# A change to a kernel

A Trainium2 kernel in raw Bass. Each change is traced through the code before it is run; then its result is given, and at the end why.

## The inputs

From the reference program:

~~~python
D_MODEL = 1024
BATCH = 1
SEQ = 256
DEPTH = 1
DEC_BATCH = 8
DEC_SEQ = 4
PAST_LEN = 2048
PAGE_SIZE = 128
LRU_WIDTH = D_MODEL
LRU_HEADS = 16
LRU_HEAD_DIM = LRU_WIDTH // LRU_HEADS
CONV_WIDTH = 4
LRU_C = 8.0
POOL_WIDTH = D_MODEL
POOL_WINDOWS = (2, 4, 8, 16)
POOL_GROUPS = len(POOL_WINDOWS)
POOL_GROUP_DIM = POOL_WIDTH // POOL_GROUPS
POOL_BUF = max(POOL_WINDOWS) - 1
N_EXPERTS = 32
TOP_K = 4
D_EXPERT = D_MODEL
SWIGLU_LIMIT = 7.0
SWIGLU_ALPHA = 1.702
PLE_DIM = 256
EPS = 1e-6
IN_COLS = LRU_WIDTH + POOL_WIDTH + 2 * D_MODEL
kernel_name = "hybrid_rglru_pool_moe_decode_step"
~~~

The reference program's inputs, by name, type and shape:

~~~text
x_prompt: float32 [1, 256, 1024]
x_sample: float32 [8, 4, 1024]
p_prompt: float32 [1, 1, 256, 256]
p_sample: float32 [1, 8, 4, 256]
state_lru_h: float32 [1, 8, 1024]
state_conv: float32 [1, 8, 3, 1024]
state_pool: float32 [1, 8, 15, 1024]
g_mix: float32 [1, 1024]
w_in: float32 [1, 1024, 4096]
conv_w: float32 [1, 4, 1024]
conv_b: float32 [1, 1024]
w_rg_a: float32 [1, 16, 64, 64]
b_rg_a: float32 [1, 1024]
w_rg_x: float32 [1, 16, 64, 64]
b_rg_x: float32 [1, 1024]
lru_lambda: float32 [1, 1024]
pool_w: float32 [1, 4, 256, 256]
pool_scale: float32 [1, 1024]
w_proj_a: float32 [1, 1024, 1024]
w_proj_b: float32 [1, 1024, 1024]
w_out: float32 [1, 1024, 1024]
g_moe: float32 [1, 1024]
w_router: float32 [1, 1024, 32]
b_router: float32 [1, 32]
w_gate_up: float32 [1, 32, 1024, 2048]
b_gate_up: float32 [1, 32, 2048]
w_down: float32 [1, 32, 1024, 1024]
b_down: float32 [1, 32, 1024]
g_ple: float32 [1, 1024]
w_ple_gate: float32 [1, 1024, 1024]
w_ple: float32 [1, 256, 1024]
g_ple_post: float32 [1, 1024]
g_final: float32 [1024]
~~~

## The kernel

This version passes the check below. Parts that the changes do not touch are left out, as marked.

~~~python
from contextlib import ExitStack
import concourse.bass as bass
from concourse import mybir
ALU = mybir.AluOpType
ACT = mybir.ActivationFunctionType
AX = mybir.AxisListType
F32 = mybir.dt.float32
BF16 = mybir.dt.bfloat16
I32 = mybir.dt.int32
U32 = mybir.dt.uint32
P = 128
D = 1024
KC = D // P
SEQ = 256
DB, DS = 8, 4
NTOK = SEQ + DB * DS
TT = 3
ROWS = [128, 128, 32]
TAIL = 48
CONV = 4
PB = 15
PG = 4
WIN = [2, 4, 8, 16]
HIST = DB * (PB + 1 + CONV - 1)
PLE = 256
EPS = 1e-6
NE = 32
TOPK = 4
CAP = 64
PASSES = -(-NTOK // CAP)
NCH = NE * PASSES
LIMIT, ALPHA = 7.0, 1.702
XA_W = (CONV - 1) + SEQ + DB * (CONV - 1 + DS)
XC_W = XA_W - (CONV - 1)
XB_W = PB + SEQ + DB * (PB + DS)
SLOTS = 6
FRONT = [("in", 0, 0), ("in", 2, 1), ("in", 1, 2), ("in", 3, 3), ("in", 4, 4), ("in", 5, 5),
         ("in", 6, 0), ("in", 7, 1), ("b", 0, 2), ("b", 1, 3), ("a", 0, 4), ("a", 1, 5),
         ("out", 0, 0), ("out", 1, 1)]
MOE_SLOT = [2, 3, 4, 5, 0, 1]
CHUNK_BANK = {"gate": 0, "hT": 0, "xT": 1, "up": 1, "x": 2, "out": 2}
B_S, B_Y = 3, [4, 5, 6]
PAIRS = NE // 2
GATE_LOADS, SMALL_LOADS = 4, 3
GU_PIECES, PIECES = KC // 2, KC // 2 + 2
BIAS_PARTS = 3
BIAS_ROWS = BIAS_PARTS * NE
V_GMIX, V_CW, V_CB, V_BRA, V_BRX, V_LAM, V_PS, V_GMOE, V_GPLE = 0, 8, 40, 48, 56, 64, 72, 80, 88
NVEC = 96
def front_pieces():
    uses, turn = [0] * SLOTS, {}
    for w, j, s in FRONT:
        turn[(w, j)] = (s, uses[s])
        uses[s] += 1
    return turn
def z_order():
    out = []
    for p in range(4):
        out += [2 * p, 2 * p + 1, 8 + 2 * p, 9 + 2 * p]
    return out + list(range(16, 32))
def plan_psum():
    turns, uses = {}, [0] * 8
    ring, at = [0, 1, 2, 7], [0]
    def take(name, bank=None):
        if bank is None:
            bank = ring[at[0] % 4]
            at[0] += 1
        turns[name] = (bank, uses[bank])
        uses[bank] += 1
    take("vec")
    for c in range(KC):
        take(("uT", c))
    order = z_order()
    for n, c in enumerate(order):
        take(("z", c))
        if n == 0:
            for i in range(3):
                take(("hist", i), 4 + i)
        if n % 4 == 3 and n < 16:
            for i in range(4):
                take(("gate", n // 4, i), 3 + i)
# ... lines 82 to 108 left out
def plan_tail():
    names = []
    for kind in ("x2T", "pg"):
        names += [(kind, t, h) for t in range(TT) for h in range(2)]
    return {name: (n % 8, n // 8) for n, name in enumerate(names)}
def chunk_turn(kind, n):
    turn = {"gate": 0, "hT": 1, "xT": 0, "up": 1, "x": -1, "out": 2}[kind]
    return CHUNK_BANK[kind], (max(0, 2 * n + turn) if isinstance(n, int) else n * 2 + turn)
def last_product(w, j):
    if w == "in":
        return ("z", [c for c in z_order() if c // 4 == j][-1])
    return ("out", j, TT - 1) if w == "out" else (w, 4 * j + 3)
def hybrid_layer(nc, x_prompt, x_sample, p_prompt, p_sample, state_lru_h, state_conv, state_pool,
# ... lines 122 to 126 left out
    turns, bank_uses = plan_psum()
    ctx = ExitStack()
    with ctx:
        def sb(name, shape, dt=F32):
            return ctx.enter_context(nc.sbuf_tensor(name, shape, dt))
        def sem(name):
            return ctx.enter_context(nc.semaphore(name))
        ps = ctx.enter_context(nc.psum_tensor("ps", [P, 8, 512], F32))
        ring = sb("ring", [P, SLOTS, KC, 512])
        x_tok = sb("x_tok", [P, TT, D])
        u_tok = sb("u_tok", [P, TT, D])
        work = sb("work", [P, 5, KC * NTOK])
        uT, ya, yb, ga, gb = (work[:, i, :].rearrange("p (c t) -> p c t", c=KC) for i in range(5))
        ident = sb("ident", [P, P])
        before = sb("before", [P, P], BF16)
# ... lines 142 to 149 left out
        vec = sb("vec", [P, NVEC])
# ... lines 151 to 157 left out
        tail_b = sb("tail_b", [P, KC, TAIL])
        xa = sb("xa", [P, 2, 2 * XA_W])
        mixed = sb("mixed", [P, 2, NTOK])
        inv_count = sb("inv_count", [P, PB])
        stat = sb("stat", [P, 5, 4, TT])
        root_spare = sb("root_spare", [P, TT])
# ... lines 164 to 181 left out
        xb, s1, s2 = (flat_x[:, k * 2 * XB_W:(k + 1) * 2 * XB_W].rearrange("p (c w) -> p c w", c=2)
                      for k in range(3))
        raw_hist = work[:, 3, 0:D]
        raw_conv = work[:, 3, D:2 * D]
        raw_vec = work[:, 4, 0:P]
        flat_w = work[:].rearrange("p a b -> p (a b)")
        state_z = flat_w[:, 0:2 * D].rearrange("p (i d) -> p i d", i=2)
        at = KC * NTOK
        bias = flat_w[:, at:at + 3 * D]
        at += 3 * D
        state_h = flat_w[:, at:at + D]
        bias_parts = flat_w[:, at:at + 3 * D // 2].bitcast(BF16)
        at += 3 * D // 2
        g_last = flat_w[:, at:at + D]
        ple = flat_w[:, 5 * KC * NTOK - TT * D:5 * KC * NTOK].rearrange("p (t d) -> p t d", t=TT)
        g_post = gate_x[:].rearrange("p c w -> p (c w)")
        p_tok = gate_a[:].rearrange("p c w -> p (c w)")[:, 0:TT * PLE].rearrange("p (t c) -> p t c", t=TT)
        wple = poolw[:].rearrange("p a b c -> p (a b c)").rearrange("p (k c) -> p k c", k=2)
        pT = mixed
        square_row = xa[:].rearrange("p a b -> p (a b)")[:, 0:D]
        xg = flat_w[:, 0:KC * CAP].rearrange("p (c s) -> p c s", c=KC)
        gate = flat_w[:, 512:1024]
        up = flat_w[:, 1024:1536]
        sg = flat_w[:, 1536:2048]
        sel = flat_w[:, 2048:2048 + TT * CAP].rearrange("p (t s) -> p t s", s=CAP)
        hT = gate_a[:].rearrange("p c w -> p (c w)")[:, 0:KC * CAP].rearrange("p (c s) -> p c s", s=CAP)
        x_rows = gate_a[:].rearrange("p c w -> p (c w)")[:, 512:1024]
        used = poolw[:].rearrange("p a b c -> p (a b c)")
        o_pair = used[:, 0:D]
# ... lines 211 to 221 left out
        landed = [sem(f"ring_landed{s}") for s in range(SLOTS)]
        filled = [sem(f"psum_filled{b}") for b in range(8)]
        emptied = [sem(f"psum_emptied{b}") for b in range(8)]
        x_landed = [sem(f"x_landed{t}") for t in range(TT)]
        piece_landed = [sem(f"piece_landed{q}") for q in range(PIECES)]
        piece_used_up = [sem(f"piece_used_up{q}") for q in range(PIECES)]
        vec_landed = [sem(f"vec_landed{i}") for i in range(2)]
        hist_landed = sem("hist_landed")
        gates_landed = sem("gates_landed")
        small_landed = sem("small_landed")
        consts_set = sem("consts_set")
        gates_zeroed = sem("gates_zeroed")
        lam_abs = sem("lam_abs")
        lam_exp = sem("lam_exp")
        u_ready = sem("u_ready")
        xc_ready = sem("xc_ready")
        decay_ready = sem("decay_ready")
        square_ready = sem("square_ready")
        mult_ready = sem("mult_ready")
        h_scanned = sem("h_scanned")
        ya_ready = sem("ya_ready")
        mixed_ready = sem("mixed_ready")
        merged_ready = sem("merged_ready")
        x_back = sem("x_back")
# ... lines 246 to 271 left out
        dve_step = sem("dve_step")
        act_step = sem("act_step")
        pool_step = sem("pool_step")
        squares = [sem(f"squares{g}") for g in range(5)]
# ... lines 276 to 278 left out
        stat_set = sem("stat_set")
        pads_set = sem("pads_set")
        x3_ready = sem("x3_ready")
        wts_raw = sem("wts_raw")
        def tok(t):
            return slice(t * P, t * P + ROWS[t])
        def prompt_samples(buf, pad):
            return buf[:, pad:pad + SEQ], \
                buf[:, pad + SEQ:pad + SEQ + DB * (pad + DS)].rearrange("p (b w) -> p b w", b=DB)
        def quarter(q):
            rows = ring[:, MOE_SLOT[q // 2], :, :].rearrange("p a b -> p (a b)").rearrange("p (k c) -> p k c", k=4)
            return rows[:, 2 * (q % 2):2 * (q % 2) + 2, :]
        def whole_piece(q):
            return ring[:, MOE_SLOT[q], :, :].rearrange("p a b -> p (a b)")
        def column_half(name):
            t, half = (name[2], name[1]) if name[0] == "out" else (name[1], name[2])
            at = ROWS[t] * half if t == TT - 1 else 0
            return slice(at, at + ROWS[t])
        def wait_filled(eng, name):
            bank, turn = turns[name]
            eng.wait_ge(filled[bank], turn + 1)
            return bank
        def wait_read(eng, name):
            bank, turn = turns[name]
            eng.wait_ge(emptied[bank], turn + 1)
        def begin_chunk(eng, kind, n):
            bank, turn = chunk_turn(kind, n)
            eng.wait_ge(emptied[bank], turn + bank_uses[bank])
            return bank
        def chunk_filled(eng, kind, n):
            bank, turn = chunk_turn(kind, n)
            eng.wait_ge(filled[bank], turn + (bank_uses[bank] + 1))
            return bank
        def chunk_read(eng, kind, n):
            bank, turn = chunk_turn(kind, n)
            eng.wait_ge(emptied[bank], turn + (bank_uses[bank] + 1))
        def pair_bank(i):
            return B_Y[i % 3], i // 3
        tail_turns = plan_tail()
        def wait_tail_filled(eng, name):
            bank, turn = tail_turns[name]
            eng.wait_ge(t_filled[bank], turn + 1)
            return bank
        def wait_tail_read(eng, name):
            bank, turn = tail_turns[name]
            eng.wait_ge(t_emptied[bank], turn + 1)
        class Chain:
            def __init__(self, eng, s):
                self.eng, self.s, self.n = eng, s, 0
            def __call__(self, ins):
                ins.then_inc(self.s, 1)
                self.n += 1
                return self.n
            def need(self, n):
                self.eng.wait_ge(self.s, n)
            def link(self, ins):
                self.need(self(ins))
        FRONT_IN = {"in": w_in[0], "a": w_proj_a[0], "b": w_proj_b[0], "out": w_out[0]}
        vectors = [(V_GMIX, g_mix), (V_CW, conv_w), (V_CB, conv_b), (V_BRA, b_rg_a), (V_BRX, b_rg_x),
                   (V_LAM, lru_lambda), (V_PS, pool_scale), (V_GMOE, g_moe), (V_GPLE, g_ple)]
        shares = [vectors[:5], vectors[5:]]
        def load_vectors(eng, part):
            for at, v in shares[part]:
                rows = v.rearrange("a (c p) -> (a c) p", p=P) if v is not conv_w \
                    else v.rearrange("a k (c p) -> (a k c) p", p=P)
                eng.dma_start(raw_vec[at:at + rows.shape[0], :], rows).then_inc(vec_landed[part], 16)
        block = ctx.enter_context(nc.Block())
        @block.sync
        def _(sp):
            def piece(dst_slot, src):
                return sp.dma_start(ring[:, dst_slot, :, :], src.rearrange("(k p) c -> p k c", p=P))
            def front_piece_used(w, j):
                bank, turn = turns[last_product(w, j)]
                sp.wait_ge(filled[bank], turn + 1)
            for t in range(2):
                sp.dma_start(x_tok[:, t, :], x_prompt[0, P * t:P * t + P, :]).then_inc(x_landed[t], 16)
            sp.dma_start(x_tok[0:32, 2, :], x_sample.rearrange("b t d -> (b t) d")).then_inc(x_landed[2], 16)
            sp.wait_ge(gates_zeroed, 2)
            for dst, w in ((gate_a, w_rg_a), (gate_x, w_rg_x)):
                heads = w[0].rearrange("(c q) i j -> q i c j", q=2)
                for q in range(2):
                    sp.dma_start(dst[64 * q:64 * q + 64, :, 64 * q:64 * q + 64], heads[q]).then_inc(gates_landed, 16)
            for i in range(2):
                sp.wait_ge(vec_landed[i], 16 * len(shares[i]))
            holder = {}
            for w, j, s in FRONT:
                if (w, j) == ("in", 1):
                    sp.wait_ge(hist_landed, 16 * 3)
                    sp.dma_start(poolw[:], pool_w[0].rearrange("g (k p) c -> p g k c", p=P)).then_inc(small_landed, 16)
                    sp.dma_start(wrouter[:], w_router[0].rearrange("(k p) e -> p k e", p=P)).then_inc(small_landed, 16)
                    sp.dma_start(brouter[:], b_router[0:1, :].partition_broadcast(P)).then_inc(small_landed, 16)
                if s in holder:
                    front_piece_used(*holder[s])
                piece(s, FRONT_IN[w][:, 512 * j:512 * j + 512]).then_inc(landed[s], 16)
                holder[s] = (w, j)
            gu_rows = w_gate_up[0].rearrange("e k c -> (e k) c")
            dn_rows = w_down[0].rearrange("e k c -> (e k) c")
            def piece_used(q, n):
                if q == GU_PIECES - 1 or q == PIECES - 1:
                    chunk_filled(sp, "up" if q < GU_PIECES else "out", n - 1)
                else:
                    sp.wait_ge(piece_used_up[q], n)
            def expert_piece(q, e):
                if q < GU_PIECES:
                    src = gu_rows[bass.ds(e * D + 2 * P * q, 2 * P), :].rearrange("(p k) c -> p (k c)", k=2)
                else:
                    src = dn_rows[bass.ds(e * D + 4 * P * (q - GU_PIECES), 4 * P), :] \
                        .rearrange("(p k) c -> p (k c)", k=4)
                sp.dma_start(whole_piece(q), src).then_inc(piece_landed[q], 16)
            for q in range(PIECES):
                front_piece_used(*holder[MOE_SLOT[q]])
                expert_piece(q, 0)
            with sp.Fori(1, NE) as e:
                for q in range(PIECES):
                    piece_used(q, e)
                    expert_piece(q, e)
            sp.wait_ge(passes_ready, 1)
            passes = sp.value_load(passes_i[0:1, 0:1], min_val=1, max_val=PASSES)
            with sp.If(passes > 1):
# ... lines 398 to 406 left out
            for t in range(TT):
                sp.wait_ge(y_ready, t + 1)
                dst = y_prompt[0, P * t:P * t + P, :] if t < 2 else y_sample.rearrange("b t d -> (b t) d")
                sp.dma_start(dst, y_tok[0:ROWS[t], t, :]).then_inc(y_stored, 16)
            sp.wait_ge(y_stored, 16 * TT)
        @block.gpsimd
        def _(pool):
            nc.gpsimd.memset(ident[:], 0.0).then_inc(pool_step, 1)
            nc.gpsimd.memset(before[:], 1.0).then_inc(pool_step, 1)
            pool.wait_ge(pool_step, 2)
            nc.gpsimd.affine_select(out=ident[:], in_=ident[:], compare_op=ALU.not_equal, fill=1.0, base=0,
                                    pattern=[[-1, P]], channel_multiplier=1).then_inc(consts_set, 1)
            nc.gpsimd.affine_select(out=before[:], in_=before[:], compare_op=ALU.is_gt, fill=0.0, base=0,
                                    pattern=[[1, P]], channel_multiplier=-1).then_inc(consts_set, 1)
            nc.gpsimd.memset(ones[:], 1.0).then_inc(consts_set, 1)
            nc.gpsimd.iota(iota_cap[:], pattern=[[1, CAP]], base=0, channel_multiplier=0,
# ... lines 423 to 458 left out
            for dst, src in stores:
                pool.dma_start(dst, src).then_inc(state_stored, 16)
            pool.wait_ge(state_stored, 16 * (len(stores) + 1))
            wait_filled(pool, ("a", KC - 1))
            for i in range(BIAS_PARTS):
# ... lines 464 to 474 left out
        def _(pe):
            def begin(name):
                bank, turn = turns[name]
                if turn:
                    pe.wait_ge(emptied[bank], turn)
                return bank
            def turn_block(bank, col, src, rows, width=P):
                return pe.transpose(ps[0:width, bank, col:col + rows], src, ident[0:rows, 0:rows])
            def product(name, pairs, out, ready=None):
                b = begin(name)
                for k, (lhs, rhs) in enumerate(pairs):
                    if ready is not None:
                        pe.wait_ge(ready, k + 1)
                    mm = pe.matmul(out(b), lhs, rhs, start=(k == 0), stop=(k == len(pairs) - 1))
                mm.then_inc(filled[b], 1)
            def wait_piece(w, j):
                s, turn = piece_turn[(w, j)]
                pe.wait_ge(landed[s], 16 * (turn + 1))
                return s
            def channel_block(name, s, c, rhs):
                col = (c % 4) * P
                product(name, [(ring[:, s, k, col:col + P], rhs[:, k, :]) for k in range(KC)],
                        lambda b: ps[:, b, 0:NTOK])
            def column_products(kind, t, rows, weights):
                names = [("out", h, t) if kind == "out" else (kind, t, h) for h in range(2)]
                if t < TT - 1:
                    for name, w in zip(names, weights):
                        product(name, list(zip(rows, w)), lambda b: ps[0:ROWS[t], b, :],
                                merged_ready if name == ("out", 0, 0) else None)
                    return
                banks = [begin(name) for name in names]
                for k, row in enumerate(rows):
                    for name, w, b in zip(names, weights, banks):
                        mm = pe.matmul(ps[column_half(name), b, :], row, w[k], start=(k == 0),
                                       stop=(k == len(rows) - 1))
                        if k == len(rows) - 1:
                            mm.then_inc(filled[b], 1)
            pe.wait_ge(consts_set, 5)
            for i in range(2):
                pe.wait_ge(vec_landed[i], 16 * len(shares[i]))
            b = begin("vec")
            turn_block(b, 0, raw_vec[0:NVEC, :], NVEC).then_inc(filled[b], 1)
            pe.wait_ge(u_ready, TT)
            for c in range(KC):
                b = begin(("uT", c))
                for t in range(TT):
                    mm = turn_block(b, t * P, u_tok[0:ROWS[t], t, c * P:c * P + P], ROWS[t])
                mm.then_inc(filled[b], 1)
            def turn_histories():
                pe.wait_ge(hist_landed, 16 * 3)
                for i in range(3):
                    b = begin(("hist", i))
                    for c in range(3 * i, min(3 * i + 3, KC)):
                        turn_block(b, (c % 3) * HIST, raw_hist[:, c * P:c * P + P], P)
                        mm = turn_block(b, (c % 3) * HIST + P, raw_conv[0:24, c * P:c * P + P], 24)
                    mm.then_inc(filled[b], 1)
            wait_read(pe, ("uT", KC - 2))
            wait_read(pe, ("uT", KC - 1))
            seen = set()
            for n, c in enumerate(z_order()):
                s, _ = piece_turn[("in", c // 4)]
                if c // 4 not in seen:
                    wait_piece("in", c // 4)
                    seen.add(c // 4)
                channel_block(("z", c), s, c, uT)
                if n == 0:
                    turn_histories()
                if n % 4 == 3 and n < 16:
                    p = n // 4
                    if p == 0:
                        pe.wait_ge(gates_landed, 16 * GATE_LOADS)
                    pe.wait_ge(xc_ready, p + 1)
                    for i in range(4):
                        w = gate_a if i < 2 else gate_x
                        product(("gate", p, i), [(w[:, 2 * p + i % 2, :], xc[:, i % 2, :])],
                                lambda b: ps[:, b, 0:XC_W])
# ... lines 551 to 560 left out
            def turn_state(i, src):
                for h in range(2):
                    b = begin(("state", i, h))
                    for c in range(4):
                        mm = turn_block(b, c * P, src[:, 4 * h + c, :], P, TAIL)
                    mm.then_inc(filled[b], 1)
            turn_state(0, tail_a)
            turn_state(1, tail_b)
# ... lines 569 to 575 left out
            for t in range(TT):
                b = begin(("pT", t))
                for k in range(2):
                    mm = turn_block(b, k * P, p_tok[0:ROWS[t], t, k * P:k * P + P], ROWS[t])
                mm.then_inc(filled[b], 1)
            for c in range(KC):
                s = wait_piece("a", c // 4)
                channel_block(("a", c), s, c, ya)
            slots = [wait_piece("out", half) for half in range(2)]
            def turn_residual(t):
                for h in range(2):
                    wait_read(pe, ("out", h, t))
                for h in range(2):
                    b = begin(("xT", t, h))
                    for c in range(4):
                        mm = turn_block(b, c * P, x_tok[0:ROWS[t], t, (4 * h + c) * P:(4 * h + c) * P + P], ROWS[t])
                    mm.then_inc(filled[b], 1)
            def router_logits(t):
                for h in range(2):
                    wait_read(pe, ("xT", t, h))
                M = min(ROWS[t], 64)
                for r in range(0, ROWS[t], M):
                    for k in range(KC):
                        mm = pe.matmul(ps[r:r + M, b, t * NE:t * NE + NE], uT[:, k, t * P + r:t * P + r + M],
                                       wrouter[:, k, :], start=(k == 0), stop=(k == KC - 1))
                return mm
# ... lines 602 to 614 left out
            def embed(t, halves):
                if t == TT - 1:
                    column_products("ple", t, [pT[:, k, tok(t)] for k in range(2)],
                                    [[wple[:, k, 512 * h:512 * h + 512] for k in range(2)] for h in range(2)])
                    return
                for h in halves:
                    product(("ple", t, h), [(pT[:, k, tok(t)], wple[:, k, 512 * h:512 * h + 512]) for k in range(2)],
                            lambda b: ps[0:ROWS[t], b, :])
# ... lines 623 to 633 left out
            def half(g):
                return slice(g * CAP, g * CAP + CAP)
            def gather(n):
                pe.wait_ge(sel_ready, n + 1)
                b = begin_chunk(pe, "x", n)
                for t in range(TT):
                    for g in range(2):
                        mm = pe.matmul(ps[half(g), b, :], sel[:, t, :], x_tok[:, t, 512 * g:512 * g + 512],
                                       start=(t == 0), stop=(t == TT - 1))
                mm.then_inc(filled[b], 1)
            def turn_rows(kind, n, blocks):
                b = begin_chunk(pe, kind, n)
                for j, block in enumerate(blocks):
                    mm = pe.transpose(ps[:, b, j * P:j * P + P], block, ident[:])
                mm.then_inc(filled[b], 1)
# ... lines 649 to 652 left out
            def begin_sums(kind, n, pick, at):
                b = begin_chunk(pe, kind, n)
                for g in range(2):
                    pe.matmul(ps[half(g), b, :], pick[0:BIAS_ROWS, :],
                              bias_parts[0:BIAS_ROWS, at + 512 * g:at + 512 * g + 512],
                              start=True, stop=False)
# ... lines 659 to 697 left out
            with pe.Fori(0, passes) as c:
                with pe.Fori(0, PAIRS) as e2:
# ... lines 700 to 724 left out
                    for t in range(TT):
# ... lines 726 to 728 left out
                        for h in range(2):
                            bank, turn = pair_bank(2 * t + h)
                            pe.matmul(ps[column_half(("y", t, h)), bank, :], sel_wT[:, t, 0:ROWS[t]],
                                      o_pair[:, 512 * h:512 * h + 512], start=True, stop=True).then_inc(filled[bank], 1)
            def begin_tail(name):
                bank, turn = tail_turns[name]
                if turn:
                    pe.wait_ge(t_emptied[bank], turn)
                return bank
# ... lines 738 to 746 left out
            def gate_rows(k, h):
                return quarter(k // 2)[:, k % 2, 512 * h:512 * h + 512]
# ... lines 749 to 765 left out
                            mm.then_inc(t_filled[b], 1)
        @block.scalar
        def _(act):
            step = Chain(act, act_step)
            load_vectors(act, 0)
            def square_sums(g, t, src, scratch):
                nc.scalar.activation(scratch[0:ROWS[t], :], src, ACT.Square,
                                     accum_out=stat[0:ROWS[t], g, 0, t:t + 1]).then_inc(squares[g], 1)
            act.wait_ge(stat_set, 1)
            for t in range(TT):
                act.wait_ge(x_landed[t], 16)
                if t:
                    act.wait_ge(squares[0], t)
                square_sums(0, t, x_tok[0:ROWS[t], t, :], work[:, 0, 0:D])
            act.wait_ge(means[0], 1)
            nc.scalar.activation(stat[:, 0, 2, :], stat[:, 0, 1, :], ACT.Sqrt).then_inc(roots[0], 1)
            act.wait_ge(lam_abs, 1)
            nc.scalar.activation(lam[:, 2, :], lam[:, 1, :], ACT.Exp, scale=-1.0).then_inc(lam_exp, 1)
            def z_block(name, buf, pad, hist, tail_buf):
                b = wait_filled(act, name)
                main, samples = prompt_samples(buf, pad)
                nc.scalar.copy(main, ps[:, b, 0:SEQ])
                nc.scalar.copy(samples[:, :, pad:], ps[:, b, SEQ:NTOK].rearrange("p (b t) -> p b t", b=DB))
                nc.scalar.copy(samples[:, :, 0:pad], hist.rearrange("p (b t) -> p b t", b=DB))
                nc.scalar.copy(tail_buf, ps[:, b, NTOK - TAIL:NTOK]).then_inc(emptied[b], 1)
            def z_lru(p, i):
                c = 2 * p + i
                z_block(("z", c), xa[:, p % 2, i * XA_W:(i + 1) * XA_W], CONV - 1, hist_conv[:, c, :],
                        tail_a[:, c, :])
            def z_pool(p, i):
                c = 2 * p + i
                act.wait_ge(mixed_ready, p) if p else act.wait_ge(pads_set, 1)
                z_block(("z", 8 + c), xb[:, i, :], PB, hist_pool[:, c, :], tail_b[:, c, :])
            def lru_gates(p):
                if p:
                    act.wait_ge(h_scanned, p)
                for i in range(4):
# ... lines 803 to 805 left out
                    nc.scalar.activation(dst[:, i % 2, :], ps[:, b, 0:XC_W], ACT.Sigmoid,
                                         bias=vec[:, bias + c:bias + c + 1]).then_inc(emptied[b], 1)
                if p == 0:
                    act.wait_ge(lam_set, 1)
# ... lines 810 to 817 left out
            def lru_mult(p):
                act.wait_ge(square_ready, p + 1)
                nc.scalar.activation(r_.rearrange("p c w -> p (c w)"), xa[:, p % 2, 0:2 * XC_W], ACT.Sqrt) \
                    .then_inc(mult_ready, 1)
            def lru_out(p):
                act.wait_ge(h_scanned, p + 1)
                for i in range(2):
                    nc.scalar.copy(ya[:, 2 * p + i, 0:SEQ], xc[:, i, 0:SEQ])
                    last = nc.scalar.copy(ya[:, 2 * p + i, SEQ:NTOK].rearrange("p (b t) -> p b t", b=DB),
                                          xc[:, i, SEQ:XC_W].rearrange("p (b w) -> p b w", b=DB)[:, :, CONV - 1:])
                last.then_inc(ya_ready, 1)
            def pool_out(g):
                for e in range(2):
                    b = wait_filled(act, ("pool", g, e))
                    c = 2 * g + e
                    nc.scalar.activation(yb[:, c, :], ps[:, b, 0:NTOK], ACT.Identity,
                                         scale=vec[:, V_PS + c:V_PS + c + 1]).then_inc(emptied[b], 1)
            def z_gate(c):
                b = wait_filled(act, ("z", c))
                dst = ga[:, c - 16, :] if c < 24 else gb[:, c - 24, :]
                nc.scalar.activation(dst, ps[:, b, 0:NTOK], ACT.Sigmoid).then_inc(emptied[b], 1)
            for i in range(3):
                wait_read(act, ("hist", i))
# ... lines 841 to 887 left out
            def embedded(t, h):
                b = wait_filled(act, ("ple", t, h))
                nc.scalar.copy(ple[0:ROWS[t], t, 512 * h:512 * h + 512], ps[column_half(("ple", t, h)), b, :]) \
                    .then_inc(emptied[b], 1)
            for t, h in ((0, 0), (0, 1), (2, 0), (2, 1), (1, 0)):
                embedded(t, h)
            def copy_inputs(n):
                b = chunk_filled(act, "x", n)
                nc.scalar.copy(x_rows, ps[:, b, :]).then_inc(emptied[b], 1)
# ... lines 897 to 904 left out
            act.wait_ge(means[2], 1)
            nc.scalar.activation(stat[:, 2, 2, :], stat[:, 2, 1, :], ACT.Sqrt).then_inc(roots[2], 1)
            act.wait_ge(squares[1], TT)
            for t in range(TT):
                nc.scalar.copy(x2[0:ROWS[t], t, :], x_tok[0:ROWS[t], t, :]).then_inc(x1_copied, 1)
            act.wait_ge(passes_ready, 1)
            passes = act.value_load(passes_i[0:1, 0:1], min_val=1, max_val=PASSES)
            with act.Fori(0, passes) as c:
                with act.Fori(0, PAIRS) as e2:
                    m = c * PAIRS + e2
                    for i in range(2):
# ... lines 916 to 919 left out
                        if i == 1:
                            act.wait_ge(filled[B_S], m + (bank_uses[B_S] + 1))
                            nc.scalar.copy(sel_wT.rearrange("p t s -> p (t s)"), ps[:, B_S, 0:TT * P]) \
                                .then_inc(emptied[B_S], 1)
                        b = chunk_filled(act, "out", n)
                        rows = o_pair[CAP * i:CAP * i + CAP, :]
                        nc.scalar.copy(rows[:, 0:512], ps[0:CAP, b, :])
                        nc.scalar.copy(rows[:, 512:1024], ps[CAP:2 * CAP, b, :]).then_inc(emptied[b], 1)
            for t in range(TT):
                for i in range(2 * TT):
# ... lines 930 to 932 left out
                if t:
                    act.wait_ge(squares[3], t)
                square_sums(3, t, x2[0:ROWS[t], t, :], square_tail)
            act.wait_ge(means[3], 1)
            nc.scalar.activation(stat[:, 3, 2, :], stat[:, 3, 1, :], ACT.Sqrt).then_inc(roots[3], 1)
            act.wait_ge(x2_squared, 1)
            for t in range(TT):
                R = ROWS[t]
                if t:
                    act.wait_ge(x3_ready, t)
                for half in range(2):
                    b = wait_tail_filled(act, ("pg", t, half))
                    nc.scalar.activation(sig[0:R, half, :], ps[column_half(("pg", t, half)), b, :], ACT.Sigmoid,
                                         scale=stat[0:R, 3, 3, t:t + 1]).then_inc(t_emptied[b], 1)
                nc.scalar.activation(root_spare[0:R, t:t + 1], stat[0:R, 3, 3, t:t + 1], ACT.Sqrt)
                act.wait_ge(x3_ready, t + 1)
                square_sums(4, t, x2[0:R, t, :], square_tail)
                act.wait_ge(means[4], t + 1)
                nc.scalar.activation(stat[0:R, 4, 2, t:t + 1], stat[0:R, 4, 1, t:t + 1], ACT.Sqrt) \
                    .then_inc(roots[4], 1)
                if t < TT - 1:
                    nc.scalar.activation(sig_spare[0:R, t:t + 1], stat[0:R, 3, 3, t:t + 1], ACT.Sigmoid)
        @block.vector
        def _(dve):
            step = Chain(dve, dve_step)
            V = nc.vector
            V.memset(stat[:], 1.0).then_inc(stat_set, 1)
            V.memset(gate_a[:], 0.0).then_inc(gates_zeroed, 1)
            V.memset(gate_x[:], 0.0).then_inc(gates_zeroed, 1)
            V.memset(topf[:], -1.0)
            V.memset(wts[:], 1.0)
            for k in range(PB):
                V.memset(inv_count[:, k:k + 1], 1.0 / (k + 1))
            step.link(V.memset(xa[:].rearrange("p b (c w) -> p (b c) w", c=2)[:, :, 0:CONV - 1], 0.0))
            def mean(g, rows, cols):
                V.tensor_scalar(stat[0:rows, g, 1, cols], stat[0:rows, g, 0, cols], 1.0 / D, EPS,
                                ALU.mult, ALU.add).then_inc(means[g], 1)
            dve.wait_ge(squares[0], TT)
            mean(0, P, slice(0, TT))
            dve.wait_ge(roots[0], 1)
            step.link(V.reciprocal(stat[:, 0, 3, :], stat[:, 0, 2, :]))
            for t in range(TT):
                V.tensor_scalar(u_tok[0:ROWS[t], t, :], x_tok[0:ROWS[t], t, :], stat[0:ROWS[t], 0, 3, t:t + 1], None,
                                ALU.mult).then_inc(u_ready, 1)
            dve.wait_ge(u_ready, TT)
            V.memset(xb[:, :, 0:PB], 0.0).then_inc(pads_set, 1)
            b = wait_filled(dve, "vec")
            V.tensor_copy(vec[:], ps[:, b, 0:NVEC]).then_inc(emptied[b], 1)
            wait_read(dve, "vec")
            for c in range(KC):
                b = wait_filled(dve, ("uT", c))
                V.tensor_scalar(uT[:, c, :], ps[:, b, 0:NTOK], vec[:, V_GMIX + c:V_GMIX + c + 1], None,
                                ALU.mult).then_inc(emptied[b], 1)
            for i in range(BIAS_PARTS):
                rows = slice(NE * i, NE * i + NE)
                V.tensor_copy(expert_col[rows, 0:NE], ident[rows, rows])
                V.tensor_copy(expert_col[rows, NE:NE + 1], ident[rows, NE * i:NE * i + 1])
            for c in range(3):
                b = wait_filled(dve, ("hist", c))
                V.tensor_copy(hist[:, 3 * c:min(3 * c + 3, KC), :],
                              ps[:, b, 0:(min(3 * c + 3, KC) - 3 * c) * HIST].rearrange("p (c w) -> p c w", w=HIST)) \
                    .then_inc(emptied[b], 1)
            lm = vec[:, V_LAM:V_LAM + KC]
            L = [lam[:, k, :] for k in range(12)]
# ... lines 997 to 1010 left out
            V.tensor_scalar(L[6], L[11], -8.0, None, ALU.mult)
            V.tensor_scalar(L[7], L[11], 8.0, None, ALU.mult).then_inc(lam_set, 1)
            def conv(p):
                for i in range(2):
# ... lines 1015 to 1101 left out
            def turned(dst, bank, t, at):
                return V.tensor_tensor(dst, ps[:, bank, :].rearrange("p (c t) -> p c t", c=4)[:, :, 0:ROWS[t]],
                                       vec[:, at:at + 4].unsqueeze(2).to_broadcast([P, 4, ROWS[t]]), ALU.mult)
            def inverse_root(g, t):
                R = ROWS[t]
                dve.wait_ge(squares[g], t + 1)
                mean(g, R, slice(t, t + 1))
                dve.wait_ge(roots[g], t + 1)
                return V.reciprocal(stat[0:R, g, 3, t:t + 1], stat[0:R, g, 2, t:t + 1])
            def add_out(t):
                for half in range(2):
                    b = wait_filled(dve, ("out", half, t))
                    x_half = x_tok[0:ROWS[t], t, 512 * half:512 * half + 512]
                    V.tensor_tensor(x_half, x_half, ps[column_half(("out", half, t)), b, :], ALU.add) \
                        .then_inc(emptied[b], 1)
            def channels_of(t):
                for h in range(2):
                    b = wait_filled(dve, ("xT", t, h))
                    turned(uT[:, 4 * h:4 * h + 4, tok(t)], b, t, V_GMOE + 4 * h).then_inc(emptied[b], 1)
# ... lines 1121 to 1132 left out
            for t in range(TT):
                R = ROWS[t]
# ... lines 1135 to 1163 left out
            def select(n):
                for t in range(TT):
                    last = V.tensor_scalar(sel[:, t, :], iota_cap[:], slot[:, t, bass.ds(n, 1)]
                                           if not isinstance(n, int) else slot[:, t, n:n + 1],
                                           stat[:, 1, 3, t:t + 1], ALU.is_equal, ALU.mult)
                last.then_inc(sel_ready, 1)
            def pick_expert(dst, e):
                col = expert_col[0:BIAS_ROWS, bass.ds(e, 1)] if not isinstance(e, int) else expert_col[0:BIAS_ROWS, e:e + 1]
                return V.tensor_copy(dst[0:BIAS_ROWS, :], col.to_broadcast([BIAS_ROWS, CAP]))
# ... lines 1173 to 1191 left out
            def by_channel(bank):
                return ps[:, bank, :].rearrange("p (j g s) -> p g j s", j=4, g=2)
            def in_halves(buf):
                return buf.rearrange("p (g j) s -> p g j s", g=2)
            def gathered(n):
                b = chunk_filled(dve, "xT", n)
                V.tensor_tensor(in_halves(xg), by_channel(b), in_halves(xg_gain), ALU.mult).then_inc(emptied[b], 1)
# ... lines 1199 to 1205 left out
            for t in range(TT):
                R = ROWS[t]
# ... lines 1208 to 1261 left out
            for t in range(TT):
                R = ROWS[t]
# ... lines 1264 to 1275 left out
_INS = ["x_prompt", "x_sample", "p_prompt", "p_sample", "state_lru_h", "state_conv", "state_pool", "g_mix", "w_in",
# ... lines 1277 to 1279 left out
_OUTS = [(1, SEQ, D), (DB, DS, D), (1, 1, D), (1, 1, CONV - 1, D), (1, 1, PB, D),
         (1, DB, D), (1, DB, CONV - 1, D), (1, DB, PB, D)]
def kernel(**inputs):
# ... lines 1283 to 1288 left out
    for name in _INS:
        a = _np.ascontiguousarray(inputs[name])
        arrays[f"in_{name}"] = a
        args.append(nc.dram_tensor(f"in_{name}", a.shape, _mybir.dt.from_np(a.dtype), kind="ExternalInput").ap())
    for i, shape in enumerate(_OUTS):
        args.append(nc.dram_tensor(f"out_{i}", shape, F32, kind="ExternalOutput").ap())
# ... lines 1295 to 1298 left out
~~~

## The check

Each version is built for the chip and then run in the instruction-level simulator with its race detector on. The run must end, and the outputs must be finite and agree with the reference within bounds. A version can fail by a data race, a semaphore race, a deadlock, NaN or inf, wrong values, a read of memory that it has not written, or a refusal by the build. The simulator fills memory that was never written with NaN and refuses most reads of bytes that still belong to an earlier tile.

## Change 1, to the kernel above

~~~diff
--- before.py
+++ after.py
@@ -67,9 +67,13 @@
             at[0] += 1
         turns[name] = (bank, uses[bank])
         uses[bank] += 1
-    take("vec")
-    for c in range(KC):
-        take(("uT", c))
+    for c in range(KC - 1):
+        take(("uT", c), [0, 1, 2, 7, 3, 4, 5][c])
+    take("vec0", 6)
+    take("rstd", 6)
+    take(("uT", KC - 1), 0)
+    take("vec1", 6)
+    at[0] = 1
     order = z_order()
     for n, c in enumerate(order):
         take(("z", c))
@@ -198,6 +202,8 @@
         p_tok = gate_a[:].rearrange("p c w -> p (c w)")[:, 0:TT * PLE].rearrange("p (t c) -> p t c", t=TT)
         wple = poolw[:].rearrange("p a b c -> p (a b c)").rearrange("p (k c) -> p k c", k=2)
         pT = mixed
+        rstd_row, rstd_diag = mixed[:, 0, :], mixed[:, 1, :]
+        ones_f = tail_b[:].rearrange("p c w -> p (c w)")[:, 0:P]
         square_row = xa[:].rearrange("p a b -> p (a b)")[:, 0:D]
         xg = flat_w[:, 0:KC * CAP].rearrange("p (c s) -> p c s", c=KC)
         gate = flat_w[:, 512:1024]
@@ -233,7 +239,9 @@
         gates_zeroed = sem("gates_zeroed")
         lam_abs = sem("lam_abs")
         lam_exp = sem("lam_exp")
-        u_ready = sem("u_ready")
+        ones_set = sem("ones_set")
+        diag_ready = sem("diag_ready")
+        first_landed = sem("first_half_landed")
         xc_ready = sem("xc_ready")
         decay_ready = sem("decay_ready")
         square_ready = sem("square_ready")
@@ -353,15 +361,18 @@
             for t in range(2):
                 sp.dma_start(x_tok[:, t, :], x_prompt[0, P * t:P * t + P, :]).then_inc(x_landed[t], 16)
             sp.dma_start(x_tok[0:32, 2, :], x_sample.rearrange("b t d -> (b t) d")).then_inc(x_landed[2], 16)
+            def half_piece(k0):
+                rows = FRONT_IN["in"][P * k0:P * k0 + 4 * P, 0:512].rearrange("(k p) c -> p k c", p=P)
+                return sp.dma_start(ring[:, FRONT[0][2], k0:k0 + 4, :], rows)
+            half_piece(0).then_inc(first_landed, 16)
+            half_piece(4).then_inc(landed[FRONT[0][2]], 16)
+            holder = {FRONT[0][2]: FRONT[0][:2]}
             sp.wait_ge(gates_zeroed, 2)
             for dst, w in ((gate_a, w_rg_a), (gate_x, w_rg_x)):
                 heads = w[0].rearrange("(c q) i j -> q i c j", q=2)
                 for q in range(2):
                     sp.dma_start(dst[64 * q:64 * q + 64, :, 64 * q:64 * q + 64], heads[q]).then_inc(gates_landed, 16)
-            for i in range(2):
-                sp.wait_ge(vec_landed[i], 16 * len(shares[i]))
-            holder = {}
-            for w, j, s in FRONT:
+            for w, j, s in FRONT[1:]:
                 if (w, j) == ("in", 1):
                     sp.wait_ge(hist_landed, 16 * 3)
                     sp.dma_start(poolw[:], pool_w[0].rearrange("g (k p) c -> p g k c", p=P)).then_inc(small_landed, 16)
@@ -493,6 +504,16 @@
                 return s
             def channel_block(name, s, c, rhs):
                 col = (c % 4) * P
+                if name == ("z", z_order()[0]):
+                    b = begin(name)
+                    for k in range(KC):
+                        if k % 4 == 0:
+                            pe.wait_ge(first_landed, 16) if k == 0 else pe.wait_ge(landed[s], 16)
+                        wait_read(pe, ("uT", k))
+                        mm = pe.matmul(ps[:, b, 0:NTOK], ring[:, s, k, col:col + P], rhs[:, k, :],
+                                       start=(k == 0), stop=(k == KC - 1))
+                    mm.then_inc(filled[b], 1)
+                    return
                 product(name, [(ring[:, s, k, col:col + P], rhs[:, k, :]) for k in range(KC)],
                         lambda b: ps[:, b, 0:NTOK])
             def column_products(kind, t, rows, weights):
@@ -510,16 +531,29 @@
                         if k == len(rows) - 1:
                             mm.then_inc(filled[b], 1)
             pe.wait_ge(consts_set, 5)
-            for i in range(2):
-                pe.wait_ge(vec_landed[i], 16 * len(shares[i]))
-            b = begin("vec")
-            turn_block(b, 0, raw_vec[0:NVEC, :], NVEC).then_inc(filled[b], 1)
-            pe.wait_ge(u_ready, TT)
-            for c in range(KC):
-                b = begin(("uT", c))
-                for t in range(TT):
-                    mm = turn_block(b, t * P, u_tok[0:ROWS[t], t, c * P:c * P + P], ROWS[t])
-                mm.then_inc(filled[b], 1)
+            def turn_input(c, t):
+                b = turns[("uT", c)][0]
+                mm = turn_block(b, t * P, x_tok[0:ROWS[t], t, c * P:c * P + P], ROWS[t])
+                if t == TT - 1:
+                    mm.then_inc(filled[b], 1)
+            for t in range(TT):
+                pe.wait_ge(x_landed[t], 16)
+                for c in range(KC - 1):
+                    turn_input(c, t)
+                if t == 1:
+                    pe.wait_ge(vec_landed[0], 16 * len(shares[0]))
+                    b = begin("vec0")
+                    turn_block(b, 0, raw_vec[0:V_LAM, :], V_LAM).then_inc(filled[b], 1)
+            pe.wait_ge(ones_set, 1)
+            pe.wait_ge(diag_ready, TT)
+            b = begin("rstd")
+            for t in range(TT):
+                mm = pe.matmul(ps[:, b, t * P:t * P + ROWS[t]], ones_f[0:ROWS[t], :],
+                               rstd_diag[0:ROWS[t], tok(t)], start=True, stop=True)
+            mm.then_inc(filled[b], 1)
+            begin(("uT", KC - 1))
+            for t in range(TT):
+                turn_input(KC - 1, t)
             def turn_histories():
                 pe.wait_ge(hist_landed, 16 * 3)
                 for i in range(3):
@@ -528,9 +562,7 @@
                         turn_block(b, (c % 3) * HIST, raw_hist[:, c * P:c * P + P], P)
                         mm = turn_block(b, (c % 3) * HIST + P, raw_conv[0:24, c * P:c * P + P], 24)
                     mm.then_inc(filled[b], 1)
-            wait_read(pe, ("uT", KC - 2))
-            wait_read(pe, ("uT", KC - 1))
-            seen = set()
+            seen = {0}
             for n, c in enumerate(z_order()):
                 s, _ = piece_turn[("in", c // 4)]
                 if c // 4 not in seen:
@@ -538,6 +570,9 @@
                     seen.add(c // 4)
                 channel_block(("z", c), s, c, uT)
                 if n == 0:
+                    pe.wait_ge(vec_landed[1], 16 * len(shares[1]))
+                    b = begin("vec1")
+                    turn_block(b, 0, raw_vec[0:NVEC, :], NVEC).then_inc(filled[b], 1)
                     turn_histories()
                 if n % 4 == 3 and n < 16:
                     p = n // 4
@@ -772,13 +807,14 @@
                 nc.scalar.activation(scratch[0:ROWS[t], :], src, ACT.Square,
                                      accum_out=stat[0:ROWS[t], g, 0, t:t + 1]).then_inc(squares[g], 1)
             act.wait_ge(stat_set, 1)
-            for t in range(TT):
+            nc.scalar.activation(root_spare[:, 0:1], stat[:, 0, 2, 0:1], ACT.Sqrt)
+            for t in (0, TT - 1):
                 act.wait_ge(x_landed[t], 16)
-                if t:
-                    act.wait_ge(squares[0], t)
-                square_sums(0, t, x_tok[0:ROWS[t], t, :], work[:, 0, 0:D])
+                square_sums(0, t, x_tok[0:ROWS[t], t, :], u_tok[:, t, :])
             act.wait_ge(means[0], 1)
             nc.scalar.activation(stat[:, 0, 2, :], stat[:, 0, 1, :], ACT.Sqrt).then_inc(roots[0], 1)
+            b = wait_filled(act, "rstd")
+            nc.scalar.copy(rstd_row, ps[:, b, 0:NTOK]).then_inc(emptied[b], 1)
             act.wait_ge(lam_abs, 1)
             nc.scalar.activation(lam[:, 2, :], lam[:, 1, :], ACT.Exp, scale=-1.0).then_inc(lam_exp, 1)
             def z_block(name, buf, pad, hist, tail_buf):
@@ -957,6 +993,7 @@
             step = Chain(dve, dve_step)
             V = nc.vector
             V.memset(stat[:], 1.0).then_inc(stat_set, 1)
+            V.memset(ones_f, 1.0).then_inc(ones_set, 1)
             V.memset(gate_a[:], 0.0).then_inc(gates_zeroed, 1)
             V.memset(gate_x[:], 0.0).then_inc(gates_zeroed, 1)
             V.memset(topf[:], -1.0)
@@ -967,22 +1004,29 @@
             def mean(g, rows, cols):
                 V.tensor_scalar(stat[0:rows, g, 1, cols], stat[0:rows, g, 0, cols], 1.0 / D, EPS,
                                 ALU.mult, ALU.add).then_inc(means[g], 1)
-            dve.wait_ge(squares[0], TT)
+            dve.wait_ge(x_landed[1], 16)
+            step.link(V.tensor_tensor(u_tok[:, 1, :], x_tok[:, 1, :], x_tok[:, 1, :], ALU.mult))
+            step.link(V.tensor_reduce(stat[:, 0, 0, 1:2], u_tok[:, 1, :], AX.X, ALU.add))
+            dve.wait_ge(squares[0], TT - 1)
             mean(0, P, slice(0, TT))
             dve.wait_ge(roots[0], 1)
             step.link(V.reciprocal(stat[:, 0, 3, :], stat[:, 0, 2, :]))
             for t in range(TT):
-                V.tensor_scalar(u_tok[0:ROWS[t], t, :], x_tok[0:ROWS[t], t, :], stat[0:ROWS[t], 0, 3, t:t + 1], None,
-                                ALU.mult).then_inc(u_ready, 1)
-            dve.wait_ge(u_ready, TT)
-            V.memset(xb[:, :, 0:PB], 0.0).then_inc(pads_set, 1)
-            b = wait_filled(dve, "vec")
-            V.tensor_copy(vec[:], ps[:, b, 0:NVEC]).then_inc(emptied[b], 1)
-            wait_read(dve, "vec")
+                R = ROWS[t]
+                V.tensor_scalar(rstd_diag[0:R, tok(t)], ident[0:R, 0:R], stat[0:R, 0, 3, t:t + 1], None,
+                                ALU.mult).then_inc(diag_ready, 1)
+            b = wait_filled(dve, "vec0")
+            V.tensor_copy(vec[:, 0:V_LAM], ps[:, b, 0:V_LAM]).then_inc(emptied[b], 1)
+            wait_read(dve, "vec0")
+            wait_read(dve, "rstd")
             for c in range(KC):
                 b = wait_filled(dve, ("uT", c))
-                V.tensor_scalar(uT[:, c, :], ps[:, b, 0:NTOK], vec[:, V_GMIX + c:V_GMIX + c + 1], None,
-                                ALU.mult).then_inc(emptied[b], 1)
+                V.scalar_tensor_tensor(out=uT[:, c, :], in0=ps[:, b, 0:NTOK], scalar=vec[:, V_GMIX + c:V_GMIX + c + 1],
+                                       in1=rstd_row, op0=ALU.mult, op1=ALU.mult).then_inc(emptied[b], 1)
+            V.memset(xb[:, :, 0:PB], 0.0).then_inc(pads_set, 1)
+            b = wait_filled(dve, "vec1")
+            V.tensor_copy(vec[:, V_LAM:NVEC], ps[:, b, V_LAM:NVEC]).then_inc(emptied[b], 1)
+            wait_read(dve, "vec1")
             for i in range(BIAS_PARTS):
                 rows = slice(NE * i, NE * i + NE)
                 V.tensor_copy(expert_col[rows, 0:NE], ident[rows, rows])
~~~

### Trace

1. The hunks in order.
- plan_psum: uT0..6 take banks 0,1,2,7,3,4,5; vec0, rstd and vec1 take bank 6; uT7 takes bank 0; `at[0] = 1`.
- New views: `rstd_row`, `rstd_diag` in `mixed`, `ones_f` in `tail_b`.
- Semaphores: `u_ready` goes; `ones_set`, `diag_ready`, `first_landed` come.
- SP: piece ("in",0) becomes two halves issued early; the `vec_landed` waits go; the loop runs over `FRONT[1:]`.
- PE `channel_block`: the first z block waits per k.
- PE front: transposes `x_tok` directly, then vec0, the rstd product and uT7.
- PE: the two uT waits go; `seen = {0}`; vec1 comes after z block 0.
- ACT: a warm-up Sqrt, squares only for t=0 and 2 with scratch `u_tok`, and a copy of `rstd_row`.
- DVE: memset of `ones_f`; squares of tile 1; diagonals from `ident`; vec0; fused uT; later pads and vec1.

2. PSUM turns. uT0..6 have turn 0 in banks 0,1,2,7,3,4,5. Bank 6 gives vec0 turn 0, rstd turn 1, vec1 turn 2. uT7 is (0,1). The first z takes `ring[1]`, bank 1, turn 1. The old plan had made nine ring takes, 9 % 4 = 1, so z again starts at bank 1. The histories get (4,1), (5,1), (6,3). PE issues vec1 before `turn_histories()`, which matches turns 2 and 3. The turns are consistent in the printed takes; the rest of plan_psum is partly left out.

3. Can the front deadlock? PE fills vec0 after tile 1, then waits `diag_ready` >= 3. DVE makes the diagonals before `wait_filled(dve, "vec0")`, so that wait is met. DVE's vec0 copy raises `emptied[6]` to 1, which opens `begin("rstd")`. ACT waits `filled[6]` >= 2, copies, and raises `emptied[6]` to 2. DVE's `wait_read(dve, "rstd")` then passes. uT7 needs `emptied[0]` >= 1, which DVE gives at c=0. The z block at k=7 waits `emptied[0]` >= 2, given at c=7. For vec1, PE waits `emptied[6]` >= 2, already met. No cycle appears.

4. Could different increments meet a bank 6 wait? DVE makes the first, ACT the second and DVE the third. ACT's follows `filled[6]` = 2, which PE gives only after `emptied[6]` = 1. DVE's third follows the fill of vec1, which PE starts after `emptied[6]` = 2. The increments are serial.

5. Ring halves. `half_piece(0)` fills k 0..3 of slot 0 with its own semaphore. `half_piece(4)` fills k 4..7 and raises `landed[0]` to 16. PE waits `first_landed` at k=0 and `landed[s]` at k=4. The two DMAs do not share a count, and `seen = {0}` skips only a wait made inside block 0. The next user of slot 0, ("in",6), still finds `holder[0]`. The removed `vec_landed` waits on SP guarded no ring bytes.

6. Statistics. `V.memset(stat[:], 1.0)` precedes `stat_set`, so the warm-up Sqrt reads written bytes. ACT squares tile 0 into `u_tok[:, 0, :]` and tile 2 into its own rows, so no scratch is shared. DVE waits `x_landed[1]`, then links the multiply and the reduce. `squares[0]` >= 2 covers the ACT columns. Columns 0..2 are all written when `mean(0, ...)` reads them, and rows 32..127 of column 2 hold 1.0.

7. The rstd product. `ones_f[0:R, :]` is [R,128] and `rstd_diag[0:R, tok(t)]` is [R,R], so each column on every partition is the rstd of its token. The columns are 0..127, 128..255 and 256..287. Each start clears bits but not data, and nothing accumulates later, so the values hold. `ones_f` uses 128 of 384 words of `tail_b`. ACT's first write of `tail_b` comes after its wait on `filled[6]` >= 2, which follows PE's last read and, through `ones_set`, the memset.

8. Who writes `ident` before DVE reads it? The writer is Pool: `nc.gpsimd.memset(ident[:], 0.0)`, then `affine_select(out=ident[:], ...)` with `.then_inc(consts_set, 1)`. The new reader is `V.tensor_scalar(rstd_diag[0:R, tok(t)], ident[0:R, 0:R], ...)`. Before it DVE waits on `dve_step`, `x_landed[1]`, `squares[0]` and `roots[0]`. It has no wait on `consts_set`.

9. Does some wait carry Pool's completion indirectly? `dve_step` is DVE's own. `x_landed[1]` comes from an SP DMA issued with no earlier wait. `squares[0]` and `roots[0]` come from ACT, which had waited only `stat_set`, `x_landed[0]`, `x_landed[2]` and `means[0]`; none involves Pool. `pe.wait_ge(consts_set, 5)` is on PE, and DVE's first wait on a PE product, `wait_filled(dve, "vec0")`, stands after the three diagonals. Formerly DVE's first read of `ident` was in the `expert_col` copies, after PE's "vec" and uT products, and so after `consts_set`. Every DVE line up to the diagonals is printed. The engines run on their own streams and synchronise only through semaphores, as the Trainium skill's "Trainium Architecture — The Big Picture" states. Hence the Pool writes and the DVE read of `ident` are unordered. Pool's early place in time gives no edge.

10. Remaining places. The pads memset of `xb` now follows all eight uT reads, so PE's reads of `x_tok` are behind it; the definition of `flat_x` is left out, but either buffer is then fully read. `scalar_tensor_tensor` has one PSUM tensor, one SBUF tensor and an SBUF pointer scalar, which is within the limit of one PSUM tensor input in "PSUM — Partial Sum Buffer". vec0 covers columns 0..63 from five loads and vec1 covers 64..95; `raw_vec` lies in gb, which `z_gate` writes only later. `rstd_row` is copied before `wait_read(dve, "rstd")` passes.

11. Weighing. Banks, counts, shapes and values close. The one fault is the DVE read of `ident` at the diagonals, with no path from Pool's `affine_select`. It is early, and the missing edge exists on every schedule; a detector that orders by semaphores should report it. With ordinary timing the values would probably be right, so wrong values would not come first. The forecast is a data race on `ident`.

Verdict before the run: it fails with a data race (chance of passing: 9 in 100).

### Result

The version failed with a data race.

~~~text
RaceCondition: Single-core race (core 0)
READ(ident) without proper synchronization with prior op WRITE(ident) which is Pool instruction #8, but this READ is only synchronized with Pool instructions through #4.
Prior Instruction I-264 :  PL TensorScalarAffineSelect out=[dt.float32@ident_set:[[128, 128], [1, 128]]] in=[R[Pool_val_1065353216_265], dt.float32@ident_set:[[128, 128], [1, 128]]] base=0 pattern=[[-1, 128]] channel_multiplier=1 compare_op=AluOpType.not_equal fill_value=nan  update:S[consts_set]++1
Current Instruction I-2024 : DVE TensorScalarPtr wait:S[dve_step]>=4 out=[dt.float32@mixed_set+288:[[576, 128], [1, 128]]] in=[dt.float32@ident_set:[[128, 128], [1, 128]], dt.float32@stat_set+9:[[60, 128], [1, 1]]] op0=AluOpType.mult reverse0=False op1=AluOpType.bypass reverse1=False apply_transpose=False is_tensor_scalar_addr=False is_scalar_tensor_tensor=False is_tensor_tensor_scan=False negate_second_output=False  update:S[diag_ready]++1
~~~

## Trying a fix

Steps 8 and 9 found this fault: Pool #8 (I-264) is the `affine_select` of `ident`, and I-2024, the DVE write of `rstd_diag`, knows Pool only through #4. DVE must wait on `consts_set` before the diagonals; 5, PE's own count, includes I-264 whatever the order.

~~~diff
--- before.py
+++ after.py
@@ -1012,4 +1012,5 @@
             dve.wait_ge(roots[0], 1)
             step.link(V.reciprocal(stat[:, 0, 3, :], stat[:, 0, 2, :]))
+            dve.wait_ge(consts_set, 5)
             for t in range(TT):
                 R = ROWS[t]
~~~

The wait puts I-264's increment before all three diagonals and, in DVE's stream, before the `expert_col` copies. PE already relies on the same count of 5. A deadlock would need Pool's constants to wait on later DVE work, which the printed Pool lines do not show. What remains is a second race that the first one hid, likely around the buffers whose left-out uses are not visible. Steps 2 to 7 and 10 make that less likely. Chance of passing: 85 in 100.

The patched version passed the check.

The pass confirms that the wait on `consts_set` closes the race and that no second fault was hidden in the simulator; the patched version was not run on a chip. The wait cures the fault and keeps the whole change. Count 5 also orders the diagonals after Pool's other constants, such as `before` and `ones`, which they do not read. That a count of 5 includes I-264 whatever the order holds only if Pool makes five increments in all. Part of their list is left out, so the printed lines do not show this; the try rests on PE's use of the same count, and the pass bears it out in the simulator. The later `expert_col` reads need no further mend.

## Why change 1 failed

The rule comes from the message and from the Trainium skill's "Trainium Architecture — The Big Picture": a read on one engine of what another wrote needs a semaphore path. Before the change it came through PE's fill of "vec", made after `pe.wait_ge(consts_set, 5)`. A chip is exposed too: DVE could read `ident` before Pool finishes. That Pool usually finishes first is likely, not run.

The trace in hindsight. The forecast was right. Step 9 decided it, by tracing every DVE wait back to its source and finding that `pe.wait_ge(consts_set, 5)` reached DVE only after the diagonals.

Step 10's "either buffer is then fully read" holds for the front's reads only: `x_tok` is read again by `add_out` and `gather`. The definition of `flat_x` is left out, but the kernel before the change, which passes, cleared the pads right after `u_ready`, before any wait for PE's reads of `u_tok`, so `u_tok` is unlikely. The name `x_back` suggests that `x_tok` is loaded again before those later reads, but the lines that would show it are left out.

The message credits DVE with Pool instructions through #4. Where that order comes from is not printed, and it does not reach I-264, which is #8. The patched version supports the bank turns, half loads and statistics of steps 2 to 6 and the product of step 7 in the simulator only.

To carry over. When a change makes an engine read a constant earlier, or drops a wait on another engine's product, check that a wait before the new read still leads back to the constant's writer; here the old order had come only through PE.
